# A change to a kernel

A Trainium2 kernel in raw Bass. Each change is traced through the code before it is run; then its result is given, and at the end why.

## The inputs

From the reference program:

~~~python
D_MODEL = 1024
BATCH = 1
SEQ = 512
DEPTH = 2
CHUNK = 64
Q_BLOCK = 128
HEAD_DIM = 64
ROPE_THETA = 10000.0
NORM_EPS = 1e-6
SB_HEADS = 8
SB_WIDTH = SB_HEADS * HEAD_DIM
SW_HEADS = 8
SW_KV_HEADS = 2
SW_WINDOW = 128
SW_WINDOW_CHUNKS = SW_WINDOW // CHUNK
SW_WIDTH = SW_HEADS * HEAD_DIM
SW_KV_WIDTH = SW_KV_HEADS * HEAD_DIM
DF_HEADS = 4
DF_WIDTH = DF_HEADS * 2 * HEAD_DIM
N_BRANCH = 3
IN_SPLIT_WIDTHS = (SB_WIDTH, SB_WIDTH, SB_WIDTH, SB_WIDTH,
                   SW_WIDTH, SW_KV_WIDTH, SW_KV_WIDTH, SW_WIDTH,
                   DF_WIDTH, DF_WIDTH, DF_WIDTH, DF_WIDTH,
                   N_BRANCH * D_MODEL)
IN_WIDTH = sum(IN_SPLIT_WIDTHS)
kernel_name = "hybrid_stickbreak_swa_sink_diffattn_adaln"
_drawn_inputs = setup_inputs
def setup_inputs(seed: int = 0) -> dict:
    key = jax.random.key(seed)
    ks = jax.random.split(key, 20)
    def nrm(k, shape, std):
        return jax.random.normal(k, shape, jnp.float32) * std
    return {
        "x": nrm(ks[0], (BATCH, SEQ, D_MODEL), 1.0),
        "c": nrm(ks[1], (BATCH, D_MODEL), 1.0),
        "norm_gain": 1.0 + nrm(ks[2], (DEPTH, D_MODEL), 0.01),
        "w_ada": nrm(ks[3], (DEPTH, D_MODEL, 3 * D_MODEL), 0.5 * D_MODEL ** -0.5),
        "b_ada": nrm(ks[4], (DEPTH, 3 * D_MODEL), 0.02),
        "w_in": nrm(ks[5], (DEPTH, D_MODEL, IN_WIDTH), D_MODEL ** -0.5),
        "sinks": nrm(ks[6], (DEPTH, SW_HEADS), 0.5),
        "lambda_q1": nrm(ks[7], (DEPTH, HEAD_DIM), 0.1),
        "lambda_k1": nrm(ks[8], (DEPTH, HEAD_DIM), 0.1),
        "lambda_q2": nrm(ks[9], (DEPTH, HEAD_DIM), 0.1),
        "lambda_k2": nrm(ks[10], (DEPTH, HEAD_DIM), 0.1),
        "df_subln_gain": 1.0 + nrm(ks[11], (DEPTH, 2 * HEAD_DIM), 0.01),
        "w_sb_out": nrm(ks[12], (DEPTH, SB_WIDTH, D_MODEL), SB_WIDTH ** -0.5),
        "w_sw_out": nrm(ks[13], (DEPTH, SW_WIDTH, D_MODEL), SW_WIDTH ** -0.5),
        "w_df_out": nrm(ks[14], (DEPTH, DF_WIDTH, D_MODEL), DF_WIDTH ** -0.5),
        "w_out": nrm(ks[15], (DEPTH, D_MODEL, D_MODEL), D_MODEL ** -0.5),
        "final_gain": 1.0 + nrm(ks[16], (D_MODEL,), 0.01),
    }
def setup_inputs(seed=0):
    import zlib
    import numpy as np
    out = dict(_drawn_inputs(seed))
    spreads = {}
    factors = {'norm_gain': 8.0,
     'b_ada': 3.63,
     'sinks': 8.0,
     'lambda_q1': 8.0,
     'lambda_k1': 8.0,
     'lambda_q2': 8.0,
     'lambda_k2': 8.0,
     'df_subln_gain': 8.0,
     'final_gain': 5.725}
    for name, (base, spread) in spreads.items():
        noise = np.random.default_rng([zlib.crc32(name.encode()), seed]).standard_normal(out[name].shape)
        drawn = base * np.exp(spread * noise) if base else spread * noise
        out[name] = __import__('jax').numpy.asarray(drawn.astype(out[name].dtype))
    for name, factor in factors.items():
        out[name] = (out[name] * factor).astype(out[name].dtype)
    return out
~~~

## The kernel

This version passes the check below. Parts that the changes do not touch are left out, as marked.

~~~python
import math
from contextlib import ExitStack
import numpy as np
import concourse.bass as bass
from concourse import mybir
F32 = mybir.dt.float32
F32R = mybir.dt.float32r
ALU = mybir.AluOpType
ACT = mybir.ActivationFunctionType
AX = mybir.AxisListType
P = 128
D = 1024
S = 512
DEPTH = 2
HD = 64
EPS = 1e-6
KT = D // P
QB = S // P
BW = 512
BKT = BW // P
CW = 256
SCALE = HD ** -0.5
CLIP = 30.0
NEG = -1e30
SBQ, SBK, SBV, SBZ = 0, 512, 1024, 1536
SWQ, SWK, SWZ = 2048, 2560, 2816
DFQ, DFK, DFV, DFZ = 3328, 3840, 4352, 4864
MERGE = 5376
SB, DF, SW = 0, 1, 2
Z_COL = (SBZ, DFZ, SWZ)
G_COL = (MERGE, MERGE + 2 * D, MERGE + D)
def plan_chunks_and_tiles():
    chunks, tiles = [], []
    def columns(kind, col, n_chunks, kinds=None):
        for c in range(n_chunks):
            chunks.append(("in", col + c * CW, CW))
            for half in range(2):
                i = 2 * c + half
                tiles.append((kinds[i] if kinds else (kind, i)) + (len(chunks) - 1, half))
# ... lines 40 to 50 left out
        for half in range(2):
# ... lines 52 to 59 left out
CHUNKS, TILES = plan_chunks_and_tiles()
NC, NT = len(CHUNKS), len(TILES)
FIRST_TILE = {}
LAST_TILE = {}
for _t, _x in enumerate(TILES):
    FIRST_TILE.setdefault(_x[2], _t)
    LAST_TILE[_x[2]] = _t
CHUNK_AT = {t: c for c, t in FIRST_TILE.items()}
assert NC % 2 == 0
NRAW = NC // 2
def slot_of(kind, i):
    return next(t for t, x in enumerate(TILES) if x[0] == kind and x[1] == i)
BATCHES = ([(SB, j, i) for j in range(4) for i in range(QB)] + [(DF, j, i) for j in range(4) for i in range(QB)]
           + [(SW, g, i) for g in range(2) for i in range(QB)])
NB = len(BATCHES)
SCORE_SLOTS = list(range(10, 26)) + list(range(26, 38)) + list(range(42, 46)) + [47, 49, 51, 53, 55, 57, 61, 62]
MIX_SLOTS = [s + 3 for s in SCORE_SLOTS[:32]] + [51, 53, 55, 57, 59, 62, 64, 65]
SCORES_AT = {s: b for b, s in enumerate(SCORE_SLOTS)}
MIX_AT = {s: b for b, s in enumerate(MIX_SLOTS)}
# ... lines 79 to 82 left out
FILLS_OF = {SB: 2, DF: 1, SW: 2}
NORM_AT = {slot_of("g", 4): 0, slot_of("g", 5): 1, slot_of("g", 6): 2, slot_of("z", 4): 3}
assert not set(NORM_AT) & set(MIX_AT)
ADA_TILES = list(range(16, 24)) + list(range(16))
ADA_SLOTS = (2, 4, 5, 7, 8, 10, 11, 41, 43, 49, 51, 53, 55, 57, 59, 65, 67, 70, 72, 74, 76, 80, 82, 84)
ADA_AT = {s: e for e, s in enumerate(ADA_SLOTS)}
assert len(ADA_AT) == 24 and not {s + 1 for s in ADA_SLOTS} & set(MIX_AT)
GATE_AT = ADA_SLOTS[7] + 1
SWV_AT = slot_of("swv", 0) + 2
SPLIT_LO_AT = {(t + 1 if 0 < t + 1 <= LAST_TILE[c] else t): c + 1 for t, c in CHUNK_AT.items()}
M_SPLITS = {slot_of("g", 23): [0, 1], slot_of("o", 20): [2, 3], slot_of("o", 21): [4], slot_of("o", 22): [5],
            slot_of("o", 23): [6, 7]}
def plan_turns():
    turn, piece = {}, {}
    for t in range(NT):
        if t in NORM_AT:
            turn[("norm", NORM_AT[t])] = len(turn)
        if t in MIX_AT:
            b = MIX_AT[t]
            for f in range(FILLS_OF[BATCHES[b][0]]):
                turn[("mix", b, f)] = len(turn)
                piece[(b, f)] = len(piece)
        if t == SWV_AT:
            turn["swv"] = len(turn)
        if t in ADA_AT:
            turn[("ada", ADA_AT[t])] = len(turn)
    return turn, piece
TURN, PIECE = plan_turns()
NTURN, NPIECE = len(TURN), len(PIECE)
TURNS_BEFORE = 2
ROPES = [t for t, x in enumerate(TILES) if x[0] in ("swq", "swk", "dfq", "dfk")]
COPIES = [t for t, x in enumerate(TILES) if x[0] in ("swq", "swk", "swv", "dfq", "dfk")]
SIGMOIDS = [t for t, x in enumerate(TILES) if x[0] in ("z", "g")]
TMP_USE = {t: u for u, t in enumerate(COPIES + SIGMOIDS)}
NTMP = len(TMP_USE)
assert NTMP % 2 == 0
ROPE_USES = [sum(TMP_USE[t] % 2 == s for t in ROPES) for s in range(2)]
ROPE_NO_IN_PLACE = {t: sum(TMP_USE[u] % 2 == TMP_USE[t] % 2 for u in ROPES[:n]) for n, t in enumerate(ROPES)}
ROPE_NO = {t: n for n, t in enumerate(ROPES)}
COPY_NO = {t: n for n, t in enumerate(COPIES)}
SIG_NO = {t: n for n, t in enumerate(SIGMOIDS)}
def half_of_chunk(ch, half):
    w = KT * (P if ch % NC >= NC - 2 else CW) // 2
    return slice(half * w, (half + 1) * w)
def program(nc, x, c, norm_gain, w_ada, b_ada, w_in, sinks, lambda_q1, lambda_k1, lambda_q2, lambda_k2,
            df_subln_gain, w_sb_out, w_sw_out, w_df_out, w_out, final_gain, tables, layer_table, out):
    nc.disable_value_cache = True
    x_kept = nc.dram_tensor("x_kept", [KT, P, S], F32, kind="Internal").ap()
    w_branch = (w_sb_out, w_df_out, w_sw_out)
    ctx = ExitStack()
    with ctx:
        place = [nc.sbuf_base + (-nc.sbuf_base) % 64]
        def sb(name, shape, dt=F32, at=None):
            off = place[0] if at is None else at
            t = nc.alloc_sbuf_tensor_at(name, shape, dt, offset=off)
            if at is None:
                place[0] += (4 * math.prod(shape[1:]) + 63) // 64 * 64
            return t
        def pb(name, shape):
            return ctx.enter_context(nc.psum_tensor(name, shape, F32))
        def sem(name):
            return ctx.enter_context(nc.semaphore(name))
# ... lines 145 to 162 left out
        dfk = sb("dfk", [P, 4, S])
        dfv = sb("dfv", [P, QB, BW])
        tmp = sb("tmp", [P, 2, S])
        off_swapped = place[0]
        swapped = sb("swapped", [P, 2, S])
        wts = sb("wts", [P, 2, 2, S])
        wk1 = sb("wk1", [P, 2, S])
        wk2 = sb("wk2", [P, 2, S])
        wT = sb("wT", [P, 2, S])
        table = sb("table", [P, 3 * P + 2 * S])
        ones = sb("ones", [P, S])
        rstd = sb("rstd", [P, S])
        ada_raw = sb("ada_raw", [P, 2, KT * P])
        ada_acc = sb("ada_acc", [P, P])
        stat = sb("stat", [P, 2, 6, 4])
        cols = sb("cols", [P, 88])
        ccol = sb("ccol", [P, 3, KT])
        layer_cols = sb("layer_cols", [P, DEPTH, 10])
        lc = sb("lc", [P, 10])
        lam_in = sb("lam_in", [P, DEPTH, 4, HD], at=off_swapped)
        lam_w = sb("lam_w", [P, DEPTH, 2, HD])
        lam_s = sb("lam_s", [P, DEPTH, 2, 2])
        sink_in = sb("sink_in", [P, DEPTH, 8])
        li_in = sb("li_in", [P, DEPTH, 2])
        mod_next = sb("mod_next", [P, 24])
# ... lines 188 to 206 left out
        proj = [pb(f"proj{i}", [P, S]) for i in range(2)]
        score = [pb(f"score{i}", [P, 2, S]) for i in range(2)]
        turned = pb("turned", [P, S])
        mixed = pb("mixed", [P, S])
# ... lines 211 to 216 left out
        ada_added = sem("ada_added")
        ada_used, ada_row_kept = sem("ada_used"), [sem(f"ada_row_kept{i}") for i in range(2)]
        ada_in = [sem(f"ada_in{i}") for i in range(2)]
        ada_prod, ada_part, ada_sum = sem("ada_prod"), sem("ada_part"), sem("ada_sum")
        sq_done, sq_sum, sq_total = sem("sq_done"), sem("sq_sum"), sem("sq_total")
        ms_log, rstd_done = sem("ms_log"), sem("rstd_done")
        mod_done, gate_done, gs_done, lc_done = sem("mod_done"), sem("gate_done"), sem("gs_done"), sem("lc_done")
# ... lines 224 to 231 left out
        turn_done, turn_free, piece_used = sem("turn_done"), sem("turn_free"), sem("piece_used")
# ... lines 233 to 248 left out
        def turn_no(L, key):
            return TURNS_BEFORE + L * NTURN + TURN[key]
        def tile_read(L, t):
            kind, i, _, _ = TILES[t]
            return {
                "sbq": lambda: (sbq_done, L * 4 + i + 1),
                "sbk": lambda: (sbk_done, L * 4 + i + 1),
                "sbv": lambda: (v_done, L * 8 + i + 1),
                "dfv": lambda: (v_done, L * 8 + 4 + i + 1),
                "z": lambda: (z_silu, L * 12 + i + 1),
                "o": lambda: (o_mul, L * 24 + i + 1),
                "w": lambda: (x_new, (L + 1) * KT + i + 1),
                "g": lambda: (u_arg, L * 36 + SIG_NO[t] + 1),
            }.get(kind, lambda: (tmp_in, L * len(COPIES) + COPY_NO[t] + 1))()
        def tmp_used(L, u):
            t = next(t for t in TMP_USE if TMP_USE[t] == u)
            kind, i, _, _ = TILES[t]
            if kind == "swv":
                return turn_done, turn_no(L, "swv") + 1
            if kind == "z":
                return y_lo_done, L * 12 + i + 1
            if kind == "g":
                return g_done, L * 24 + i + 1
            return rope_done, L * len(ROPES) + ROPE_NO[t] + 1
        def scores_read(L, b):
            if BATCHES[b][0] == SB:
                return sb_arg, L * 16 + b + 1
            if BATCHES[b][0] == DF:
                return df_exp, L * 32 + 2 * (b - 16) + 2
            return sw_exp, L * 32 + 4 * (b - 32) + 4
        def weights_ready(L, b):
            if BATCHES[b][0] == SB:
                return sb_weights, L * 16 + b + 1
            if BATCHES[b][0] == DF:
                return df_weights, L * 16 + b - 16 + 1
            return sw_weights, L * 8 + b - 32 + 1
        block = ctx.enter_context(nc.Block())
        @block.sync
        def _(sp):
# ... lines 288 to 296 left out
            def load_chunk(L, ch):
                what, at, width = CHUNKS[ch]
                if what == "branch":
                    src = w_branch[at][L].rearrange("(k p) n -> p k n", p=P)[:, :, width:width + 512]
                    dst = w_raw[:, ch % 2].rearrange("p (k n) -> p k n", k=BKT)
                else:
                    src = (w_in if what == "in" else w_out)[L].rearrange("(k p) n -> p k n", p=P)[:, :, at:at + width]
                    dst = w_raw[:, ch % 2, 0:KT * width].rearrange("p (k n) -> p k n", k=KT)
                sp.dma_start(dst, src).then_inc(raw_in[ch % 2], 16)
# ... lines 306 to 311 left out
            def around_tile(L, t):
                kind, i, _, _ = TILES[t]
                if t in ROPE_NO:
                    s = TMP_USE[t] % 2
                    sp.wait_ge(tmp_in, L * len(COPIES) + COPY_NO[t] + 1)
                    for q in range(4):
                        sp.dma_start(swapped[32 * q:32 * q + 32, s, :],
                                     tmp[32 * (q ^ 1):32 * (q ^ 1) + 32, s, :]).then_inc(swap_in[s], 16)
                if kind == "dfq" and i == 0:
                    sp.wait_ge(rope_done, L * len(ROPES) + 5)
                    sp.dma_start(swk[HD:P, 0, :], swk[0:HD, 0, :]).then_inc(k_twice, 16)
                    sp.dma_start(swk[0:HD, 1, :], swk[HD:P, 1, :]).then_inc(k_twice, 16)
            def load_ada(L, e):
                n = ADA_TILES[e]
                if e >= 2:
                    sp.wait_ge(ada_sum, L * 24 + e - 1)
                else:
                    sp.wait_ge(x_new, (L + 1) * KT)
                sp.dma_start(ada_raw[:, e % 2].rearrange("p (k n) -> p k n", k=KT),
                             w_ada[L if e < 8 else (L + 1) % DEPTH].rearrange("(k p) n -> p k n", p=P)[
                                 :, :, n * P:(n + 1) * P]).then_inc(ada_in[e % 2], 16)
            with sp.Fori(0, DEPTH) as L:
# ... lines 334 to 337 left out
                for n in range(KT):
                    sp.wait_ge(x_new, (L + 1) * KT)
                    sp.dma_start(x_kept[n], xm[:, n, :]).then_inc(x_out, 16)
                for ch in range(2, NC + 1):
                    if ch == NC - 2:
                        for n in range(KT):
                            sp.wait_ge(x_out, (L + 1) * 16 * KT)
                            sp.wait_ge(m_lo_done, L * KT + n + 1)
                            sp.dma_start(xm[:, n, :], x_kept[n]).then_inc(x_back[n], 16)
                    sp.wait_ge(w_lo_done, L * NC + ch - 1)
                    if ch < NC:
                        load_chunk(L, ch)
                    else:
                        load_chunk((L + 1) % DEPTH, 0)
                    for t in range(FIRST_TILE[ch - 2], LAST_TILE[ch - 2] + 1):
                        around_tile(L, t)
                    for t in range(FIRST_TILE[ch], LAST_TILE[ch] + 1) if ch < NC else ():
                        if t in ADA_AT and ADA_AT[t] >= 2:
                            load_ada(L, ADA_AT[t])
            for n, up_to in ((0, 2), (2, 4), (4, 6), (6, 7), (7, 8)):
                cc = slice(n * P, up_to * P)
                sp.wait_ge(f_kept, up_to)
                sp.dma_start(out[0].rearrange("(m p) d -> p m d", p=P)[:, :, cc], out_rows[:, :, cc]
                             ).then_inc(out_done, 16)
            sp.wait_ge(out_done, 5 * 16)
        @block.gpsimd
        def _(pool):
            for l in range(DEPTH):
                for i, v in enumerate((lambda_q1, lambda_k1, lambda_q2, lambda_k2)):
                    pool.dma_start(lam_in[:, l, i, :], v[l].partition_broadcast(P)).then_inc(small_in, 16)
                pool.dma_start(sink_in[:, l, :], sinks[l].partition_broadcast(P)).then_inc(small_in, 16)
                pool.dma_start(li_in[:, l, :], layer_table[l].partition_broadcast(P)).then_inc(small_in, 16)
            def add_squares(Lp):
                for n in range(1, KT - 1):
                    pool.wait_ge(sq_done, Lp * KT + n + 1)
                    if n > 1:
                        pool.wait_ge(sq_sum, Lp * 6 + n - 1)
                    nc.gpsimd.tensor_tensor(wts[:, 0, 1, :], wts[:, 0, 0, :] if n == 1 else wts[:, 0, 1, :],
                                            wts[:, n % 2, 0, :], ALU.add).then_inc(sq_sum, 1)
# ... lines 377 to 392 left out
            def ada_piece(L, e):
                m = L * 24 + e + 1
                v = ada_raw[:, e % 2].rearrange("p (k n) -> p k n", k=KT)
                pool.wait_ge(ada_in[e % 2], (L * 12 + e // 2 + 1) * 16)
                nc.gpsimd.tensor_tensor(v, v, ccol[:, 2, :].unsqueeze(2).broadcast_to([P, KT, P]), ALU.mult
                                        ).then_inc(ada_prod, 1)
                pool.wait_ge(ada_prod, m)
                nc.gpsimd.tensor_tensor(v[:, 0:4], v[:, 0:4], v[:, 4:8], ALU.add).then_inc(ada_part, 1)
                pool.wait_ge(ada_part, 2 * m - 1)
                nc.gpsimd.tensor_tensor(v[:, 0:2], v[:, 0:2], v[:, 2:4], ALU.add).then_inc(ada_part, 1)
                pool.wait_ge(ada_part, 2 * m)
                if e:
                    pool.wait_ge(turn_done, turn_no(L, ("ada", e - 1)) + 1)
                nc.gpsimd.tensor_tensor(ada_acc[:], v[:, 0, :], v[:, 1, :], ALU.add).then_inc(ada_sum, 1)
            pool.wait_ge(c_step, 3)
            add_squares(0)
            with pool.Fori(0, DEPTH) as L:
                for k in range(KT):
                    pool.wait_ge(a_hi_done, L * KT + k + 1)
                    nc.gpsimd.tensor_tensor(a_lo[:, k, :], wts[:, k % 2, k // 2 % 2, :], a_hi[:, k, :].bitcast(F32),
                                            ALU.subtract).then_inc(a_lo_done, 1)
                for t, (kind, i, ch, part) in enumerate(TILES):
                    if t - 1 in NORM_AT:
                        j = NORM_AT[t - 1]
                        pool.wait_ge(norm_rstd, L * 4 + j + 1)
                        nc.gpsimd.tensor_tensor(dfq[:, j, :], dfq[:, j, :], dfk[:, j, :], ALU.mult
                                                ).then_inc(norm_done, 1)
# ... lines 420 to 423 left out
                    for n in M_SPLITS.get(t - 1, ()):
                        pool.wait_ge(m_hi_done, L * KT + n + 1)
                        nc.gpsimd.tensor_tensor(a_lo[:, n, :], xm[:, n, :], a_hi[:, n, :].bitcast(F32),
                                                ALU.subtract).then_inc(m_lo_done, 1)
                add_squares(L + 1)
        @block.tensor
        def _(pe):
            def sum_squares(Lp, first=False):
                pe.wait_ge(sq_sum, Lp * 6 + 6)
                if not first:
                    pe.wait_ge(mix_kept, Lp * NB)
                nc.tensor.matmul(mixed[:], ones[:, 0:P], wts[:, 0, 1, :], start=True, stop=False)
                pe.wait_ge(sq_done, Lp * KT + KT)
                nc.tensor.matmul(mixed[:], ones[:, 0:P], wts[:, 1, 0, :], start=False, stop=True
                                 ).then_inc(sq_total, 1)
            pe.wait_ge(table_in, 16)
            pe.wait_ge(rows_in, 80)
            pe.wait_ge(ones_set, 1)
            nc.tensor.transpose(turned[:, 0:n_rows], vec_rows[0:n_rows, :], ident[0:n_rows, 0:n_rows]
                                ).then_inc(turn_done, 1)
            pe.wait_ge(x_in, 16)
            for k in range(KT):
# ... lines 446 to 452 left out
            for step, k in enumerate((0, 2, 4, None, 6, 7)):
# ... lines 454 to 465 left out
                last.then_inc(ada_used, 1)
            pe.wait_ge(turn_free, 1)
            for n in range(16):
                if n % 8 == 0:
                    pe.wait_ge(ada_row_kept[n // 8], 1)
                last = nc.tensor.matmul(turned[:, n:n + 1], ada_row[0:1, n * P:(n + 1) * P], ones[0:1, 0:1],
                                        start=True, stop=True)
            last.then_inc(turn_done, 1)
            def keep_clock(times):
                for _ in range(times):
                    nc.tensor.matmul(proj[0][:], ones[:, 0:P], ones[:], start=True, stop=True)
            def first_tiles(L):
                pe.wait_ge(w_lo_done, L * NC + 1)
                pe.wait_ge(x_new, (L + 1) * KT)
                keep_clock(2)
                W = [w[:, 0].rearrange("p (k n) -> p k n", k=KT) for w in (w_hi, w_lo)]
                for k in range(KT):
                    for w, act_, ready in ((0, a_hi, a_hi_done), (1, a_hi, a_hi_done), (0, a_lo, a_lo_done)):
                        pe.wait_ge(ready, L * KT + k + 1)
                        for t in range(2):
                            first, final = k == 0 and ready is a_hi_done and w == 0, k == KT - 1 and act_ is a_lo
                            last = nc.tensor.matmul(proj[t][:], W[w][:, k, t * P:(t + 1) * P], act_[:, k, :],
                                                    start=first, stop=final)
                            if final:
                                last.then_inc(proj_done, 1)
            def tile_quarter(L, t, quarter):
                kind, i, ch, part = TILES[t]
                bank = proj[t % 2]
                if quarter == 0:
                    pe.wait_ge(w_lo_done, L * NC + ch + 1)
                    pe.wait_ge(*tile_read(L, t - 2))
                if kind in ("sbv", "dfv"):
                    W = [w[:, ch % 2].rearrange("p (k n) -> p k n", k=KT) for w in (w_hi, w_lo)]
                    for n in range(12 * quarter, 12 * quarter + 12):
                        m, k, term = n // 24, n % 24 // 3, n % 3
                        tok = (2 * part + m) * P
                        act = (a_hi, a_hi, a_lo)[term]
                        last = nc.tensor.matmul(bank[:, m * CW:(m + 1) * CW], act[:, k, tok:tok + P],
                                                W[(0, 1, 0)[term]][:, k, :], start=(n % 24 == 0), stop=(n % 24 == 23))
                else:
                    kts = BKT if kind == "o" else KT
                    width = CHUNKS[ch][2] if kind != "o" else 512
                    W = [w[:, ch % 2, 0:kts * width].rearrange("p (k n) -> p k n", k=kts) for w in (w_hi, w_lo)]
                    R = (y_hi, y_lo) if kind == "o" else (a_hi, a_lo)
                    per = 3 * kts // 4
                    for n in range(per * quarter, per * quarter + per):
                        k, term = n // 3, n % 3
                        if term == 0 and kind == "o" and i % 8 == 0:
                            pe.wait_ge(y_lo_done, L * 12 + i // 2 + k + 1)
                        if term == 0 and kind == "w" and i == 0:
                            pe.wait_ge(m_lo_done, L * KT + k + 1)
                        last = nc.tensor.matmul(bank[:], W[(0, 0, 1)[term]][:, k, part * P:(part + 1) * P],
                                                R[(0, 1, 0)[term]][:, k, :],
                                                start=(n == 0), stop=(n == 3 * kts - 1))
                if quarter == 3:
                    last.then_inc(proj_done, 1)
# ... lines 522 to 548 left out
            def turn_weights(L, b, f):
                br, j, i = BATCHES[b]
                W = wts[:, b % 2]
                if f == 0:
                    pe.wait_ge(*weights_ready(L, b))
                pe.wait_ge(turn_free, turn_no(L, ("mix", b, f)))
                if br == SW:
                    blocks = [W[:, half, 256 * f + P * kk:256 * f + P * kk + P]
                              for half in range(2) for kk in range(2) if i or kk]
                else:
                    blocks = [W[:, f, P * m:P * m + P] for m in range(i + 1)]
                for n, blk in enumerate(blocks):
                    last = nc.tensor.transpose(turned[:, n * P:(n + 1) * P], blk, ident)
                last.then_inc(turn_done, 1)
            def mix(L, b, f):
                br, j, i = BATCHES[b]
                g = PIECE[(b, f)]
                W = wT[:, g % 2]
# ... lines 567 to 591 left out
            with pe.Fori(0, DEPTH) as L:
                first_tiles(L)
                for t in range(2, NT):
                    b = MIX_AT.get(t)
                    fills = FILLS_OF[BATCHES[b][0]] if b is not None else 0
                    if t in NORM_AT:
                        j = NORM_AT[t]
                        pe.wait_ge(norm_sq, L * 4 + j + 1)
                        pe.wait_ge(turn_free, turn_no(L, ("norm", j)))
                        nc.tensor.matmul(turned[:], ones[:, 0:P], dfk[:, j, :], start=True, stop=True
                                         ).then_inc(turn_done, 1)
                    if fills:
                        turn_weights(L, b, 0)
# ... lines 605 to 614 left out
                    if t == SWV_AT:
                        use = TMP_USE[t - 2]
                        pe.wait_ge(tmp_in, L * len(COPIES) + COPY_NO[t - 2] + 1)
                        pe.wait_ge(turn_free, turn_no(L, "swv"))
                        for m in range(QB):
                            last = nc.tensor.transpose(turned[:, m * P:(m + 1) * P],
                                                       tmp[:, use % 2, m * P:(m + 1) * P], ident)
                        last.then_inc(turn_done, 1)
                    if t in ADA_AT:
                        e = ADA_AT[t]
                        pe.wait_ge(ada_sum, L * 24 + e + 1)
                        pe.wait_ge(turn_free, turn_no(L, ("ada", e)))
                        nc.tensor.matmul(turned[:, 0:1], ada_acc[:], ones[:, 0:1], start=True, stop=True
                                         ).then_inc(turn_done, 1)
                    tile_quarter(L, t, 3)
                    if fills == 2:
# ... lines 631 to 644 left out
        def _(act):
            def square(Lp, n):
                act.wait_ge(x_new, Lp * KT + n + 1)
                if n >= 2:
                    act.wait_ge(sq_sum, Lp * 6 + max(n - 2, 1))
                nc.scalar.activation(wts[:, n % 2, 0, :], xm[:, n, :], ACT.Square).then_inc(sq_done, 1)
            def rms(Lp):
                act.wait_ge(sq_total, Lp + 1)
                nc.scalar.activation(rstd[:], mixed[:], ACT.Ln, bias=eps, scale=1.0 / D).then_inc(ms_log, 1)
                act.wait_ge(ms_log, Lp + 1)
                nc.scalar.activation(rstd[:], rstd[:], ACT.Exp, scale=-0.5).then_inc(rstd_done, 1)
# ... lines 656 to 664 left out
            def split_hi(L, ch, half):
                if half == 0:
                    act.wait_ge(raw_in[ch % 2], (L * NRAW + (ch + 1) // 2 + (1 - ch % 2)) * 16)
                if ch >= 2 and half == 0:
                    act.wait_ge(proj_done, L * NT + LAST_TILE[ch - 2] + 1)
                w = half_of_chunk(ch, half)
                last = nc.scalar.copy(w_hi[:, ch % 2, w], w_raw[:, ch % 2, w])
                if half == 1:
                    last.then_inc(w_hi_done, 1)
# ... lines 674 to 678 left out
            def weights_out(L, b):
                n, W = (BATCHES[b][2] + 1) * P, wts[:, b % 2]
                act.wait_ge(sb_cap, L * 16 + b + 1)
                nc.scalar.activation(W[:, :, 0:n], W[:, :, 0:n], ACT.Exp).then_inc(sb_weights, 1)
            def log_of_sigmoid(L, t):
                kind, i, _, _ = TILES[t]
                s, m = TMP_USE[t] % 2, L * 36 + SIG_NO[t] + 1
                act.wait_ge(u_in, m)
                nc.scalar.activation(swapped[:, s, :], tmp[:, s, :], ACT.Exp, scale=-1.0).then_inc(u_exp, 1)
                act.wait_ge(u_exp, m)
                nc.scalar.activation(swapped[:, s, :], swapped[:, s, :], ACT.Ln, bias=1.0).then_inc(u_log, 1)
            def sigmoid(L, t):
                kind, i, _, _ = TILES[t]
                s = TMP_USE[t] % 2
                act.wait_ge(u_arg, L * 36 + SIG_NO[t] + 1)
                if kind == "z":
                    nc.scalar.activation(tmp[:, s, :], tmp[:, s, :], ACT.Exp, scale=-1.0).then_inc(z_sig, 1)
                else:
                    nc.scalar.activation(sbq[:, i % 4, :], tmp[:, s, :], ACT.Exp, scale=-1.0).then_inc(g_done, 1)
# ... lines 698 to 711 left out
            def logarithms(L, b):
                n = (BATCHES[b][2] + 1) * P
                act.wait_ge(sb_exp, L * 16 + b + 1)
                nc.scalar.activation(wk1[:, :, 0:n], wk1[:, :, 0:n], ACT.Ln, bias=1.0).then_inc(sb_log, 1)
# ... lines 716 to 729 left out
            def keep_mixed(L, b):
                br, j, q = BATCHES[b]
                act.wait_ge(piece_used, L * NPIECE + PIECE[(b, FILLS_OF[br] - 1)] + 1)
                if br == SW:
                    nc.scalar.copy(swq[:, 2 * j:2 * j + 2, q * P:(q + 1) * P],
                                   mixed[:, 0:2 * P].rearrange("p (a n) -> p a n", a=2)).then_inc(mix_kept, 1)
                else:
                    nc.scalar.copy((sbq if br == SB else dfq)[:, j, q * P:(q + 1) * P], mixed[:, 0:P]
                                   ).then_inc(mix_kept, 1)
            def piece(L, b, f):
                br, j, q = BATCHES[b]
                g = PIECE[(b, f)]
                n = (4 if q else 2) * P if br == SW else (q + 1) * P
                if g >= 2:
                    act.wait_ge(piece_used, L * NPIECE + g - 1)
                act.wait_ge(turn_done, turn_no(L, ("mix", b, f)) + 1)
                nc.scalar.copy(wT[:, g % 2, 0:n], turned[:, 0:n]).then_inc(turn_free, 1)
            with act.Fori(0, DEPTH) as L:
                for k in range(KT):
                    act.wait_ge(a_full, L * KT + k + 1)
                    nc.scalar.copy(a_hi[:, k, :], wts[:, k % 2, k // 2 % 2, :]).then_inc(a_hi_done, 1)
                    if k in (4, 6):
                        split_hi(L, 1, k // 2 - 2)
                for t, (kind, i, ch, part) in enumerate(TILES):
                    b, mb = SCORES_AT.get(t - 1), MIX_AT.get(t)
                    br = BATCHES[b][0] if b is not None else None
# ... lines 756 to 793 left out
                    if t + 1 in NORM_AT:
                        j = NORM_AT[t + 1]
                        act.wait_ge(mix_kept, L * NB + 16 + 4 * j + 4)
                        nc.scalar.activation(dfk[:, j, :], dfq[:, j, :], ACT.Square).then_inc(norm_sq, 1)
                    if t in ADA_AT:
                        n = ADA_TILES[ADA_AT[t]]
                        if n == 0:
                            act.wait_ge(mod_done, L + 1)
                        act.wait_ge(turn_done, turn_no(L, ("ada", ADA_AT[t])) + 1)
                        nc.scalar.copy(mod_next[:, n:n + 1], turned[:, 0:1]).then_inc(turn_free, 1)
                    bank = proj[t % 2]
                    if t in COPY_NO:
                        u = TMP_USE[t]
# ... lines 807 to 827 left out
        def _(dve):
# ... lines 829 to 875 left out
            def split_lo(L, ch, half):
                if half == 0:
                    dve.wait_ge(w_hi_done, L * NC + ch + 1)
                w = half_of_chunk(ch, half)
                last = nc.vector.tensor_tensor(w_lo[:, ch % 2, w], w_raw[:, ch % 2, w], w_hi[:, ch % 2, w].bitcast(F32),
                                               ALU.subtract)
                if half == 1:
                    last.then_inc(w_lo_done, 1)
            def soften(L, b):
# ... lines 885 to 888 left out
                dve.wait_ge(sb_log, m)
                nc.vector.tensor_tensor(wk2[:, :, 0:n], sc[:, :, 0:n], wk1[:, :, 0:n], ALU.max).then_inc(sb_soft, 1)
                dve.wait_ge(sb_soft, m)
                nc.vector.tensor_tensor(wk2[:, :, dg], wk2[:, :, dg], below.unsqueeze(1).broadcast_to([P, 2, P]),
                                        ALU.mult).then_inc(sb_cut, 1)
                dve.wait_ge(sb_cut, m)
                for half in range(2):
                    back = slice(n - 1, None, -1)
                    nc.vector.tensor_tensor_scan(wk1[:, half, back], ones[:, 0:n], wk2[:, half, back], 0.0,
                                                 ALU.mult, ALU.add).then_inc(sb_scan, 1)
                dve.wait_ge(sb_scan, L * 32 + 2 * b + 2)
                if b >= 2:
                    dve.wait_ge(turn_done, turn_no(L, ("mix", b - 2, 1)) + 1)
                nc.vector.tensor_tensor(W[:, :, 0:n], sc[:, :, 0:n], wk1[:, :, 0:n], ALU.subtract).then_inc(sb_arg, 1)
                dve.wait_ge(sb_arg, m)
                nc.vector.tensor_tensor(W[:, :, dg], W[:, :, dg], cap.unsqueeze(1).broadcast_to([P, 2, P]),
                                        ALU.min).then_inc(sb_cap, 1)
            def softmax_difference(L, b):
                br, j, q = BATCHES[b]
# ... lines 908 to 922 left out
            def four(t3, lo):
                return t3.rearrange("p a (b n) -> p a b n", b=2)[:, :, :, lo:256]
            def by_head(s4):
                return s4.rearrange("p (b a) -> p a b", b=2)
# ... lines 927 to 940 left out
            def clip(L, t):
                s, u = TMP_USE[t] % 2, TMP_USE[t]
                dve.wait_ge(*tmp_used(L, u - 2))
                dve.wait_ge(proj_done, L * NT + t + 1)
                nc.vector.tensor_scalar(tmp[:, s, :], proj[t % 2][:], -CLIP, None, ALU.max).then_inc(u_in, 1)
            def softplus(L, t):
                s, m = TMP_USE[t] % 2, L * 36 + SIG_NO[t] + 1
                dve.wait_ge(u_log, m)
                nc.vector.scalar_tensor_tensor(out=tmp[:, s, :], in0=proj[t % 2][:], scalar=-1.0,
                                               in1=swapped[:, s, :], op0=ALU.mult, op1=ALU.max).then_inc(u_arg, 1)
# ... lines 951 to 964 left out
            def merge(L, t):
                _, i, _, _ = TILES[t]
                br, n, gate = i // 8, i % 8, sbq[:, i % 4, :]
                dve.wait_ge(g_done, L * 24 + i + 1)
                dve.wait_ge(proj_done, L * NT + t + 1)
                if br == 0:
                    dve.wait_ge(x_out, (L + 1) * 16 * KT)
                    nc.vector.tensor_tensor(xm[:, n, :], proj[t % 2][:], gate, ALU.mult).then_inc(o_mul, 1)
                else:
                    nc.vector.tensor_tensor(gate, proj[t % 2][:], gate, ALU.mult).then_inc(o_mul, 1)
                    dve.wait_ge(o_mul, L * 24 + i + 1)
                    nc.vector.tensor_tensor(xm[:, n, :], xm[:, n, :], gate, ALU.add).then_inc(merged, 1)
            with dve.Fori(0, DEPTH) as L:
# ... lines 978 to 982 left out
                nc.vector.tensor_copy(lc[:], layer_cols[:, L, :]).then_inc(lc_done, 1)
                dve.wait_ge(mod_done, L + 1)
                nc.vector.scalar_tensor_tensor(out=gs[:], in0=mod[:, 8:16], scalar=1.0,
                                               in1=cols[:, bass.ds(ng_row + 8 * L, 8)], op0=ALU.add, op1=ALU.mult
                                               ).then_inc(gs_done, 1)
                dve.wait_ge(rstd_done, L + 1)
                for k in range(KT):
# ... lines 990 to 995 left out
                    dve.wait_ge(a_scaled, L * KT + k + 1)
                    nc.vector.tensor_scalar(h, h, gs[:, k:k + 1], mod[:, k:k + 1],
                                            ALU.mult, ALU.add).then_inc(a_full, 1)
                for t, (kind, i, ch, part) in enumerate(TILES):
                    b = SCORES_AT.get(t - 1)
                    if b is not None:
                        br, j, q = BATCHES[b]
# ... lines 1003 to 1007 left out
                        elif br == DF:
                            m = L * 16 + b - 16 + 1
                            nc.vector.memset(sc[0:HD, :, n - HD:n], NEG).then_inc(df_mask, 1)
                            dve.wait_ge(df_mask, m)
                            nc.vector.tensor_reduce(st[:, 0, 0:2], sc[:, :, 0:n], AX.X, ALU.max).then_inc(df_max, 1)
# ... lines 1013 to 1015 left out
                        else:
# ... lines 1017 to 1019 left out
                            nc.vector.memset(v[0:HD, :, :, 192:256], NEG).then_inc(sw_mask, 1)
                            dve.wait_ge(turn_done, turn_no(L, ("mix", b - 2, FILLS_OF[BATCHES[b - 2][0]] - 1)) + 1)
                            if q:
                                nc.vector.memset(v[HD:P, :, :, 64:128], NEG)
# ... lines 1024 to 1029 left out
                            nc.vector.scalar_tensor_tensor(out=st[:, 1, :], in0=st[:, 0, :], scalar=-1.0,
                                                           in1=neg_sink[:, 4 * j:4 * j + 4], op0=ALU.mult,
                                                           op1=ALU.min).then_inc(sw_neg, 1)
                            dve.wait_ge(sw_neg, m)
                            nc.vector.tensor_tensor(st[:, 3, :], st[:, 1, :], neg_sink[:, 4 * j:4 * j + 4],
                                                    ALU.subtract).then_inc(sw_gap, 1)
                    halves = [0, 1] if t in SPLIT_LO_AT else []
                    if halves and b is None:
                        split_lo(L, SPLIT_LO_AT[t], halves.pop(0))
                    if t - 1 in SIG_NO:
# ... lines 1040 to 1058 left out
                    if t == SWV_AT:
                        dve.wait_ge(turn_done, turn_no(L, "swv") + 1)
                        nc.vector.tensor_copy(swv[:], turned[:].rearrange("p (m n) -> p m n", m=QB)
                                              ).then_inc(turn_free, 1)
                    if t == GATE_AT:
                        dve.wait_ge(turn_free, turn_no(L, ("ada", 7)) + 1)
                        nc.vector.tensor_tensor(mod[:, 16:24], mod_next[:, 16:24],
                                                cols[:, bass.ds(ba_row + 24 * L + 16, 8)], ALU.add
                                                ).then_inc(gate_done, 1)
# ... lines 1068 to 1080 left out
                    elif kind == "w":
                        dve.wait_ge(gate_done, L + 1)
                        dve.wait_ge(x_back[i], (L + 1) * 16)
                        dve.wait_ge(proj_done, L * NT + t + 1)
                        nc.vector.scalar_tensor_tensor(out=xm[:, i, :], in0=bank[:], scalar=mod[:, 16 + i:17 + i],
                                                       in1=xm[:, i, :], op0=ALU.mult, op1=ALU.add).then_inc(x_new, 1)
            dve.wait_ge(rstd_done, DEPTH + 1)
            for n in range(KT):
                if n >= 2:
                    dve.wait_ge(f_turned, n - 1)
# ... lines 1091 to 1093 left out
def shape_tables():
    q, k = np.arange(P)[:, None], np.arange(P)[None, :]
    below = (k < q)
    inv = np.float32(1.0) / (np.float32(10000.0) ** (np.arange(0, HD, 2, dtype=np.float32) / np.float32(HD)))
    ang = inv[:, None] * np.arange(S, dtype=np.float32)[None, :]
    cos, sin = np.cos(ang), np.sin(ang)
    tables = np.concatenate([np.eye(P), below, np.where(below, 0.0, NEG), np.tile(cos, (4, 1)),
                             np.concatenate([-sin, sin, -sin, sin])], axis=1).astype(np.float32)
    first = [0.8 - 0.6 * math.exp(-0.3 * i) for i in range(DEPTH)]
    return tables, np.array([[v, 1.0 - v] for v in first], np.float32)
_INS = ["x", "c", "norm_gain", "w_ada", "b_ada", "w_in", "sinks", "lambda_q1", "lambda_k1", "lambda_q2", "lambda_k2",
        "df_subln_gain", "w_sb_out", "w_sw_out", "w_df_out", "w_out", "final_gain"]
def kernel(**inputs):
# ... lines 1107 to 1113 left out
    args = [nc.dram_tensor(n, a.shape, mybir.dt.from_np(a.dtype), kind="ExternalInput").ap()
            for n, a in arrays.items()]
    out = nc.dram_tensor("out", [1, S, D], F32, kind="ExternalOutput").ap()
# ... lines 1117 to 1120 left out
~~~

## The check

Each version is built for the chip and then run in the instruction-level simulator with its race detector on. The run must end, and the outputs must be finite and agree with the reference within bounds. A version can fail by a data race, a semaphore race, a deadlock, NaN or inf, wrong values, a read of memory that it has not written, or a refusal by the build. The simulator fills memory that was never written with NaN and refuses most reads of bytes that still belong to an earlier tile.

## Change 1, to the kernel above

~~~diff
--- before.py
+++ after.py
@@ -84,10 +84,14 @@
 NORM_AT = {slot_of("g", 4): 0, slot_of("g", 5): 1, slot_of("g", 6): 2, slot_of("z", 4): 3}
 assert not set(NORM_AT) & set(MIX_AT)
 ADA_TILES = list(range(16, 24)) + list(range(16))
-ADA_SLOTS = (2, 4, 5, 7, 8, 10, 11, 41, 43, 49, 51, 53, 55, 57, 59, 65, 67, 70, 72, 74, 76, 80, 82, 84)
-ADA_AT = {s: e for e, s in enumerate(ADA_SLOTS)}
-assert len(ADA_AT) == 24 and not {s + 1 for s in ADA_SLOTS} & set(MIX_AT)
-GATE_AT = ADA_SLOTS[7] + 1
+ADA_AT = {s: e for e, s in enumerate((2, 4, 6, 8, 12, 21, 28, 36, 42, 44, 46, 48, 52, 54, 56, 58, 63, 65, 67, 69,
+                                      73, 75, 77, 79))}
+ROW_AT = {9: 0, 40: 1, 49: 2, 60: 3, 70: 4, 80: 5}
+NROW = len(ROW_AT)
+assert not {s + 1 for s in ROW_AT} & set(MIX_AT)
+assert all(min(s for s, e in ADA_AT.items() if e == 4 * q + 3) <= t for t, q in ROW_AT.items())
+assert all(s_ >= t + 2 for t, q in ROW_AT.items() for s_, e in ADA_AT.items() if e == 4 * q + 4)
+GATE_AT = 60
 SWV_AT = slot_of("swv", 0) + 2
 SPLIT_LO_AT = {(t + 1 if 0 < t + 1 <= LAST_TILE[c] else t): c + 1 for t, c in CHUNK_AT.items()}
 M_SPLITS = {slot_of("g", 23): [0, 1], slot_of("o", 20): [2, 3], slot_of("o", 21): [4], slot_of("o", 22): [5],
@@ -104,8 +108,8 @@
                 piece[(b, f)] = len(piece)
         if t == SWV_AT:
             turn["swv"] = len(turn)
-        if t in ADA_AT:
-            turn[("ada", ADA_AT[t])] = len(turn)
+        if t in ROW_AT:
+            turn[("ada", ROW_AT[t])] = len(turn)
     return turn, piece
 TURN, PIECE = plan_turns()
 NTURN, NPIECE = len(TURN), len(PIECE)
@@ -128,6 +132,7 @@
             df_subln_gain, w_sb_out, w_sw_out, w_df_out, w_out, final_gain, tables, layer_table, out):
     nc.disable_value_cache = True
     x_kept = nc.dram_tensor("x_kept", [KT, P, S], F32, kind="Internal").ap()
+    mod_kept = nc.dram_tensor("mod_kept", [NROW, P, 4], F32, kind="Internal").ap()
     w_branch = (w_sb_out, w_df_out, w_sw_out)
     ctx = ExitStack()
     with ctx:
@@ -166,21 +171,23 @@
         off_swapped = place[0]
         swapped = sb("swapped", [P, 2, S])
         wts = sb("wts", [P, 2, 2, S])
+        off_wk1 = place[0]
         wk1 = sb("wk1", [P, 2, S])
         wk2 = sb("wk2", [P, 2, S])
         wT = sb("wT", [P, 2, S])
         table = sb("table", [P, 3 * P + 2 * S])
-        ones = sb("ones", [P, S])
+        ones = sb("ones", [P, P])
         rstd = sb("rstd", [P, S])
         ada_raw = sb("ada_raw", [P, 2, KT * P])
-        ada_acc = sb("ada_acc", [P, P])
+        ada_acc = sb("ada_acc", [P, P, 4])
+        mod_row = sb("mod_row", [1, P, 4])
         stat = sb("stat", [P, 2, 6, 4])
         cols = sb("cols", [P, 88])
         ccol = sb("ccol", [P, 3, KT])
         layer_cols = sb("layer_cols", [P, DEPTH, 10])
         lc = sb("lc", [P, 10])
         lam_in = sb("lam_in", [P, DEPTH, 4, HD], at=off_swapped)
-        lam_w = sb("lam_w", [P, DEPTH, 2, HD])
+        lam_w = sb("lam_w", [P, DEPTH, 2, HD], at=off_wk1)
         lam_s = sb("lam_s", [P, DEPTH, 2, 2])
         sink_in = sb("sink_in", [P, DEPTH, 8])
         li_in = sb("li_in", [P, DEPTH, 2])
@@ -217,7 +224,8 @@
         ada_added = sem("ada_added")
         ada_used, ada_row_kept = sem("ada_used"), [sem(f"ada_row_kept{i}") for i in range(2)]
         ada_in = [sem(f"ada_in{i}") for i in range(2)]
-        ada_prod, ada_part, ada_sum = sem("ada_prod"), sem("ada_part"), sem("ada_sum")
+        mod_out = sem("mod_out")
+        mod_in, ada_prod, ada_part, ada_sum = sem("mod_in"), sem("ada_prod"), sem("ada_part"), sem("ada_sum")
         sq_done, sq_sum, sq_total = sem("sq_done"), sem("sq_sum"), sem("sq_total")
         ms_log, rstd_done = sem("ms_log"), sem("rstd_done")
         mod_done, gate_done, gs_done, lc_done = sem("mod_done"), sem("gate_done"), sem("gs_done"), sem("lc_done")
@@ -351,6 +359,16 @@
                         load_chunk((L + 1) % DEPTH, 0)
                     for t in range(FIRST_TILE[ch - 2], LAST_TILE[ch - 2] + 1):
                         around_tile(L, t)
+                    for t in range(FIRST_TILE[ch - 3], LAST_TILE[ch - 3] + 1) if ch > 2 else ():
+                        if t in ROW_AT:
+                            sp.wait_ge(turn_free, turn_no(L, ("ada", ROW_AT[t])) + 1)
+                            sp.dma_start(mod_kept[ROW_AT[t]:ROW_AT[t] + 1], mod_row[:]).then_inc(mod_out, 16)
+                    for t in range(FIRST_TILE[ch - 4], LAST_TILE[ch - 4] + 1) if ch > 3 else ():
+                        if t in ROW_AT:
+                            q = ROW_AT[t]
+                            n = ADA_TILES[4 * q]
+                            sp.wait_ge(mod_out, (L * NROW + q + 1) * 16)
+                            sp.dma_start(mod_next[:, n:n + 4], mod_kept[q]).then_inc(mod_in, 16)
                     for t in range(FIRST_TILE[ch], LAST_TILE[ch] + 1) if ch < NC else ():
                         if t in ADA_AT and ADA_AT[t] >= 2:
                             load_ada(L, ADA_AT[t])
@@ -401,9 +419,9 @@
                 pool.wait_ge(ada_part, 2 * m - 1)
                 nc.gpsimd.tensor_tensor(v[:, 0:2], v[:, 0:2], v[:, 2:4], ALU.add).then_inc(ada_part, 1)
                 pool.wait_ge(ada_part, 2 * m)
-                if e:
-                    pool.wait_ge(turn_done, turn_no(L, ("ada", e - 1)) + 1)
-                nc.gpsimd.tensor_tensor(ada_acc[:], v[:, 0, :], v[:, 1, :], ALU.add).then_inc(ada_sum, 1)
+                if e and e % 4 == 0:
+                    pool.wait_ge(turn_done, turn_no(L, ("ada", e // 4 - 1)) + 1)
+                nc.gpsimd.tensor_tensor(ada_acc[:, :, e % 4], v[:, 0, :], v[:, 1, :], ALU.add).then_inc(ada_sum, 1)
             pool.wait_ge(c_step, 3)
             add_squares(0)
             with pool.Fori(0, DEPTH) as L:
@@ -432,9 +450,9 @@
                 pe.wait_ge(sq_sum, Lp * 6 + 6)
                 if not first:
                     pe.wait_ge(mix_kept, Lp * NB)
-                nc.tensor.matmul(mixed[:], ones[:, 0:P], wts[:, 0, 1, :], start=True, stop=False)
+                nc.tensor.matmul(mixed[:], ones[:], wts[:, 0, 1, :], start=True, stop=False)
                 pe.wait_ge(sq_done, Lp * KT + KT)
-                nc.tensor.matmul(mixed[:], ones[:, 0:P], wts[:, 1, 0, :], start=False, stop=True
+                nc.tensor.matmul(mixed[:], ones[:], wts[:, 1, 0, :], start=False, stop=True
                                  ).then_inc(sq_total, 1)
             pe.wait_ge(table_in, 16)
             pe.wait_ge(rows_in, 80)
@@ -473,7 +491,7 @@
             last.then_inc(turn_done, 1)
             def keep_clock(times):
                 for _ in range(times):
-                    nc.tensor.matmul(proj[0][:], ones[:, 0:P], ones[:], start=True, stop=True)
+                    nc.tensor.matmul(proj[0][:], ones[:], table[:, 0:S], start=True, stop=True)
             def first_tiles(L):
                 pe.wait_ge(w_lo_done, L * NC + 1)
                 pe.wait_ge(x_new, (L + 1) * KT)
@@ -598,7 +616,7 @@
                         j = NORM_AT[t]
                         pe.wait_ge(norm_sq, L * 4 + j + 1)
                         pe.wait_ge(turn_free, turn_no(L, ("norm", j)))
-                        nc.tensor.matmul(turned[:], ones[:, 0:P], dfk[:, j, :], start=True, stop=True
+                        nc.tensor.matmul(turned[:], ones[:], dfk[:, j, :], start=True, stop=True
                                          ).then_inc(turn_done, 1)
                     if fills:
                         turn_weights(L, b, 0)
@@ -620,11 +638,11 @@
                             last = nc.tensor.transpose(turned[:, m * P:(m + 1) * P],
                                                        tmp[:, use % 2, m * P:(m + 1) * P], ident)
                         last.then_inc(turn_done, 1)
-                    if t in ADA_AT:
-                        e = ADA_AT[t]
-                        pe.wait_ge(ada_sum, L * 24 + e + 1)
-                        pe.wait_ge(turn_free, turn_no(L, ("ada", e)))
-                        nc.tensor.matmul(turned[:, 0:1], ada_acc[:], ones[:, 0:1], start=True, stop=True
+                    if t in ROW_AT:
+                        q = ROW_AT[t]
+                        pe.wait_ge(ada_sum, L * 24 + 4 * q + 4)
+                        pe.wait_ge(turn_free, turn_no(L, ("ada", q)))
+                        nc.tensor.matmul(turned[0:1, :], ones[:, 0:1], ada_acc[:].rearrange("p n j -> p (n j)"), start=True, stop=True
                                          ).then_inc(turn_done, 1)
                     tile_quarter(L, t, 3)
                     if fills == 2:
@@ -748,8 +766,8 @@
                 for k in range(KT):
                     act.wait_ge(a_full, L * KT + k + 1)
                     nc.scalar.copy(a_hi[:, k, :], wts[:, k % 2, k // 2 % 2, :]).then_inc(a_hi_done, 1)
-                    if k in (4, 6):
-                        split_hi(L, 1, k // 2 - 2)
+                    if k in (2, 4):
+                        split_hi(L, 1, k // 2 - 1)
                 for t, (kind, i, ch, part) in enumerate(TILES):
                     b, mb = SCORES_AT.get(t - 1), MIX_AT.get(t)
                     br = BATCHES[b][0] if b is not None else None
@@ -795,12 +813,12 @@
                         j = NORM_AT[t + 1]
                         act.wait_ge(mix_kept, L * NB + 16 + 4 * j + 4)
                         nc.scalar.activation(dfk[:, j, :], dfq[:, j, :], ACT.Square).then_inc(norm_sq, 1)
-                    if t in ADA_AT:
-                        n = ADA_TILES[ADA_AT[t]]
-                        if n == 0:
-                            act.wait_ge(mod_done, L + 1)
-                        act.wait_ge(turn_done, turn_no(L, ("ada", ADA_AT[t])) + 1)
-                        nc.scalar.copy(mod_next[:, n:n + 1], turned[:, 0:1]).then_inc(turn_free, 1)
+                    if t in ROW_AT:
+                        q = ROW_AT[t]
+                        if q:
+                            act.wait_ge(mod_out, (L * NROW + q) * 16)
+                        act.wait_ge(turn_done, turn_no(L, ("ada", q)) + 1)
+                        nc.scalar.copy(mod_row[:].rearrange("o n j -> o (n j)"), turned[0:1, :]).then_inc(turn_free, 1)
                     bank = proj[t % 2]
                     if t in COPY_NO:
                         u = TMP_USE[t]
@@ -894,7 +912,7 @@
                 dve.wait_ge(sb_cut, m)
                 for half in range(2):
                     back = slice(n - 1, None, -1)
-                    nc.vector.tensor_tensor_scan(wk1[:, half, back], ones[:, 0:n], wk2[:, half, back], 0.0,
+                    nc.vector.tensor_tensor_scan(wk1[:, half, back], ones[:, 0:1].broadcast_to([P, n]), wk2[:, half, back], 0.0,
                                                  ALU.mult, ALU.add).then_inc(sb_scan, 1)
                 dve.wait_ge(sb_scan, L * 32 + 2 * b + 2)
                 if b >= 2:
@@ -996,6 +1014,8 @@
                     dve.wait_ge(a_scaled, L * KT + k + 1)
                     nc.vector.tensor_scalar(h, h, gs[:, k:k + 1], mod[:, k:k + 1],
                                             ALU.mult, ALU.add).then_inc(a_full, 1)
+                    if k == 5:
+                        split_lo(L, 1, 0)
                 for t, (kind, i, ch, part) in enumerate(TILES):
                     b = SCORES_AT.get(t - 1)
                     if b is not None:
@@ -1033,7 +1053,7 @@
                             dve.wait_ge(sw_neg, m)
                             nc.vector.tensor_tensor(st[:, 3, :], st[:, 1, :], neg_sink[:, 4 * j:4 * j + 4],
                                                     ALU.subtract).then_inc(sw_gap, 1)
-                    halves = [0, 1] if t in SPLIT_LO_AT else []
+                    halves = [0, 1][t == 1:] if t in SPLIT_LO_AT else []
                     if halves and b is None:
                         split_lo(L, SPLIT_LO_AT[t], halves.pop(0))
                     if t - 1 in SIG_NO:
@@ -1061,7 +1081,7 @@
                         nc.vector.tensor_copy(swv[:], turned[:].rearrange("p (m n) -> p m n", m=QB)
                                               ).then_inc(turn_free, 1)
                     if t == GATE_AT:
-                        dve.wait_ge(turn_free, turn_no(L, ("ada", 7)) + 1)
+                        dve.wait_ge(mod_in, (L * NROW + 2) * 16)
                         nc.vector.tensor_tensor(mod[:, 16:24], mod_next[:, 16:24],
                                                 cols[:, bass.ds(ba_row + 24 * L + 16, 8)], ALU.add
                                                 ).then_inc(gate_done, 1)
@@ -1084,6 +1104,7 @@
                         dve.wait_ge(proj_done, L * NT + t + 1)
                         nc.vector.scalar_tensor_tensor(out=xm[:, i, :], in0=bank[:], scalar=mod[:, 16 + i:17 + i],
                                                        in1=xm[:, i, :], op0=ALU.mult, op1=ALU.add).then_inc(x_new, 1)
+                dve.wait_ge(mod_in, (L + 1) * NROW * 16)
             dve.wait_ge(rstd_done, DEPTH + 1)
             for n in range(KT):
                 if n >= 2:
~~~

### Trace

1. Hunks in order.
 - `ADA_AT` gets new slots. `ROW_AT = {9:0, 40:1, 49:2, 60:3, 70:4, 80:5}`, `NROW` = 6, `GATE_AT = 60`.
 - `plan_turns`: six "ada" turns per layer, where there were 24.
 - DRAM `mod_kept` [6,P,4].
 - SBUF: `ones` shrinks to [P,P], `ada_acc` grows to [P,P,4], `mod_row` [1,P,4] is new, `lam_w` is laid over `wk1`.
 - Semaphores `mod_out` and `mod_in`.
 - SP: a store of `mod_row` and a load into `mod_next`.
 - Pool: `ada_acc[:, :, e % 4]`, with a wait on every fourth piece.
 - PE: `ones[:]`, `keep_clock` reading `table`, and a row matmul into `turned[0:1, :]`.
 - ACT: chunk 1's `split_hi` at k = 2, 4, and the row copy to `mod_row`.
 - DVE: a broadcast scan operand, an early `split_lo`, the gate wait on `mod_in`, and a wait at the layer's end.

2. Layout of a row. Pool writes piece e at column e % 4, so `"p n j -> p (n j)"` gives 512 columns. The matmul has K = 128, M = 1, N = 512 fp32, which is 2048 bytes. By the Trainium skill's PSUM page that is exactly one bank, and start=True resets its accumulation. `mod_row` holds (n, j), and `mod_kept[q]` read as [P,4] puts n on partitions. The load goes to `mod_next[:, n:n+4]` with n = ADA_TILES[4q] = 16, 20, 0, 4, 8, 12. Each group of four is contiguous, so the values land where single columns did.

3. Is `ada_acc` overwritten early? Piece 4 waits `turn_done` for row 0 and piece 8 for row 1. PE waits `ada_sum >= L*24 + 4q + 4`: 4 for the first row, 24 for the last. In layer 1 piece 0 has no wait, but layer 0's row 5 matmul at t = 80 precedes the w tiles, and `load_ada` for e < 2 waits `x_new` of the whole layer. That orders it.

4. Turn order. At t = 40 both a mix and a row exist (40 = 37 + 3). That batch is DF with one fill. `turn_weights(L, b, 0)` comes before the row matmul on PE, as in `plan_turns`. Slots 9, 49, 60, 70 and 80 are not in MIX_SLOTS. Part of the PE loop and `mix` are left out and are not judged.

5. Early splits. ACT at k = 4 needs only `a_full` of k = 4, and DVE reaches `split_lo(L, 1, 0)` after k = 5, so `w_hi_done >= L*NC + 2` is reachable without a cycle. `[0, 1][t == 1:]` gives [1] at t = 1, where SPLIT_LO_AT holds chunk 1. Each half therefore runs once and `w_lo_done` rises once. The previous layer's readers of slot 1 finished before `x_new`, on which `a_full` depends.

6. `ones` at width 128. `ones[:, 0:1].broadcast_to([P, n])` is a source with step 0, read-only. `keep_clock` reads `table[:, 0:S]` after `pe.wait_ge(table_in, 16)`, and its sums near 1e32 stay finite and are overwritten by a start=True matmul. The fill of `ones` is on a left-out line; `ones_set` already guards it. `lam_w` needs 1024 of `wk1`'s 4096 bytes and is setup data; its uses are on left-out lines.

7. `mod_row` reuse. For q ≥ 1 ACT waits `mod_out >= (L*6 + q)*16`: 16 for q = 1, 80 for q = 5. At layer 1, q = 0 has no wait. Is the layer 0 store of row 5 finished? SP loads row 5 only after `mod_out` reaches 96, DVE ends the layer with `mod_in >= 96`, and ACT's layer 1 work waits `a_full` from DVE. The chain closes it.

8. Can SP hang? It waits `turn_free` for a row in chunk ch-3, after loading chunk ch. PE needs only chunks up to ch-3 for that row, and the pieces come from earlier slots (asserted). Row 0: e = 3 sits at slot 8, row at 9. No cycle shows.

9. `mod_out` counts: is one store in flight at a time? Store q is issued with its row's chunk at ch-3, and the wait for it comes one chunk later, before the load. ROW slots lie nine or more tiles apart with chunks of at most four tiles, so the next store comes after that wait. Its increments never mix.

10. `mod_in` counts. Every load does `.then_inc(mod_in, 16)` on the one semaphore. SP never waits on `mod_in`. The first reader is DVE at t = 60: `dve.wait_ge(mod_in, (L * NROW + 2) * 16)`, which is 32 in layer 0 and 128 in layer 1. It means loads 0 and 1, which fill `mod_next[:, 16:24]`. Can load 2 be issued before that wait passes?

11. Load 2 belongs to row slot 49, in chunk c. SP issues it at ch = c+4, behind `sp.wait_ge(w_lo_done, L * NC + ch - 1)`, which asks for chunks up to c+2. DVE splits chunk c+2 at the first tile of chunk c+1, or one after. With at most four tiles in a chunk that is t ≤ 54, before DVE's gate at t = 60. The other conditions are row 2's `turn_free` (t = 49), `mod_out >= 48` and nearby ada and rope waits; none asks DVE to have passed t = 60. Load 3, from slot 60, needs chunk c'+2, split after tile 60 on DVE, so it does come after the gate.

12. So load 2 can be issued before the wait for 32 passes, with no wait on `mod_in` between it and load 1. Does SP's queue order them? The Trainium skill's DMA page says completion is not FIFO per issuing engine: each of up to 16 engines posts its own +1, and two DMAs in flight on one semaphore can fill each other's count. If both were in flight, load 2's partial increments could raise 32 while part of load 1 is missing. `mod_out >= 48` concerns a store, not load 1. In practice load 1 is issued several tiles earlier and will have landed, so values would be right. The base code separates such loads, as in `x_back[n]`, `raw_in[ch % 2]` and `ada_in[e % 2]`.

13. The layer-end wait for all six loads is sound, being the total. Loads into `mod_next[:, 0:16]` come after layer-start splits on DVE, hence after the old `mod` values were taken, as far as the printed lines show.

14. Weighing: layout, turns, early splits, `mod_row` reuse and `mod_out` all close. What stays open is whether increments of load 2 can meet the gate's wait on `mod_in` in place of load 1's. The forecast is a semaphore race on `mod_in`, with a pass possible if the detector takes the loads of one queue as ordered.

Verdict before the run: it fails with a semaphore race (chance of passing: 35 in 100).

### Result

The version passed the check.

## Why change 1 passed

A near version was refused by the build:

~~~text
ValueError: I-322: neuron-cc cannot compile the DMA traced at kernel.py:367. Its destination access pattern on mod_next_86 is [[1, 1], [24, 128], [1, 4]] ([step, count] in elements, after Bass reshaped it to match the other side), starting at element 16. Dim 0 has a step of 1, but dim 0 on SB visits partitions, which are 24 elements apart in this tensor. To stay inside one partition, make that partition dim 0 with a count of 1 and put the steps in later dims, for example tile[p : p + 1, :].rearrange("o (a b) -> o a b", b=...). To visit several partitions, step a multiple of 24 elements, or issue one DMA for each step of dim 0.
[cut]
~~~

From that version to this one (the hunks that bear on the fault; one other is left out):

~~~diff
--- before.py
+++ after.py
@@ -133,4 +133,5 @@
     nc.disable_value_cache = True
     x_kept = nc.dram_tensor("x_kept", [KT, P, S], F32, kind="Internal").ap()
+    mod_kept = nc.dram_tensor("mod_kept", [NROW, P, 4], F32, kind="Internal").ap()
     w_branch = (w_sb_out, w_df_out, w_sw_out)
     ctx = ExitStack()
@@ -224,4 +225,5 @@
         ada_used, ada_row_kept = sem("ada_used"), [sem(f"ada_row_kept{i}") for i in range(2)]
         ada_in = [sem(f"ada_in{i}") for i in range(2)]
+        mod_out = sem("mod_out")
         mod_in, ada_prod, ada_part, ada_sum = sem("mod_in"), sem("ada_prod"), sem("ada_part"), sem("ada_sum")
         sq_done, sq_sum, sq_total = sem("sq_done"), sem("sq_sum"), sem("sq_total")
@@ -360,11 +362,12 @@
                     for t in range(FIRST_TILE[ch - 3], LAST_TILE[ch - 3] + 1) if ch > 2 else ():
                         if t in ROW_AT:
+                            sp.wait_ge(turn_free, turn_no(L, ("ada", ROW_AT[t])) + 1)
+                            sp.dma_start(mod_kept[ROW_AT[t]:ROW_AT[t] + 1], mod_row[:]).then_inc(mod_out, 16)
+                    for t in range(FIRST_TILE[ch - 4], LAST_TILE[ch - 4] + 1) if ch > 3 else ():
+                        if t in ROW_AT:
                             q = ROW_AT[t]
                             n = ADA_TILES[4 * q]
-                            sp.wait_ge(turn_free, turn_no(L, ("ada", q)) + 1)
-                            if n < 16:
-                                sp.wait_ge(mod_done, L + 1)
-                            sp.dma_start(mod_next[:, n:n + 4].unsqueeze(0), mod_row[:]
-                                         ).then_inc(mod_in, 16)
+                            sp.wait_ge(mod_out, (L * NROW + q + 1) * 16)
+                            sp.dma_start(mod_next[:, n:n + 4], mod_kept[q]).then_inc(mod_in, 16)
                     for t in range(FIRST_TILE[ch], LAST_TILE[ch] + 1) if ch < NC else ():
                         if t in ADA_AT and ADA_AT[t] >= 2:
@@ -814,5 +817,5 @@
                         q = ROW_AT[t]
                         if q:
-                            act.wait_ge(mod_in, (L * NROW + q) * 16)
+                            act.wait_ge(mod_out, (L * NROW + q) * 16)
                         act.wait_ge(turn_done, turn_no(L, ("ada", q)) + 1)
                         nc.scalar.copy(mod_row[:].rearrange("o n j -> o (n j)"), turned[0:1, :]).then_inc(turn_free, 1)
~~~

The place most likely to break is the move of one row of 512 values, held on one partition of `mod_row`, into four columns on 128 partitions of `mod_next`. The deciding rule is in the message and agrees with the Trainium skill's DMA page: an SBUF-side pattern takes its partitions from dim 0 alone.

The near version wrote `mod_next[:, n:n + 4].unsqueeze(0)` straight from `mod_row[:]`. Its destination became `[[1, 1], [24, 128], [1, 4]]`, with the partition walk in dim 1, and the build refused it.

This version stores to `mod_kept[ROW_AT[t]:ROW_AT[t] + 1]`, where DRAM has no partition dimension. It then loads `mod_kept[q]`, shaped [P,4], into `mod_next[:, n:n + 4]`, whose dim 0 steps one partition.

The second hop reads DRAM that the first wrote, so `sp.wait_ge(mod_out, (L * NROW + q + 1) * 16)` orders them. `act.wait_ge(mod_out, (L * NROW + q) * 16)` protects `mod_row` from being overwritten. The dropped `mod_done` wait is covered: DVE passes `dve.wait_ge(mod_done, L + 1)` before the in-loop splits whose `w_lo_done` SP awaits.

The trace in hindsight. The forecast was wrong. Steps 10 to 12 made a possible overlap of loads on `mod_in` the likely result. They rest on "with at most four tiles in a chunk", although the tile plan is partly left out. They also assumed that load 1 can still be unfinished when SP issues load 2. Step 12 itself noted that load 1 is issued several tiles earlier and should have landed.

The printed code of the passing version does show no wait on `mod_in` between loads 1 and 2. The near version had one through ACT, `act.wait_ge(mod_in, (L * NROW + q) * 16)`, which the repair turned into a wait on `mod_out`. The Trainium skill's warning about two DMAs sharing a semaphore stands for a chip; the simulator pass does not settle it, and no chip run is shown (not run). Why the detector accepts it is not shown.

Step 2 had the decisive legality, [P,4] on both sides, but checked it only as layout, not as the dim 0 rule.

To carry over. When a DMA spreads one partition's row over many SBUF partitions, check that dim 0 of the SBUF-side pattern is the partition walk; if the row goes through DRAM, check that a full completion wait stands between store and load.
